# A change to a kernel

A Trainium2 kernel in raw Bass. Each change is traced through the code before it is run; then its result is given, and at the end why.

## The inputs

From the reference program:

~~~python
D_MODEL = 1024
BATCH = 1
SEQ = 1024
DEPTH = 2
DEC_BATCH = 8
DEC_SEQ = 4
PAST_LEN = 1024
PAGE_SIZE = 128
N_MIXERS = 2
N_SWA_LAYERS = (DEPTH + 1) // 2
N_MLA_LAYERS = DEPTH // 2
SWA_HEADS = 16
SWA_KV_HEADS = 4
SWA_GROUP = SWA_HEADS // SWA_KV_HEADS
SWA_HEAD_DIM = 64
WINDOW = 128
SWA_BLOCK = WINDOW
MLA_HEADS = 16
MLA_Q_LORA = 384
MLA_KV_LORA = 256
MLA_NOPE = 64
MLA_ROPE = 32
MLA_V = 64
MLA_Q_BLOCK = 128
ROPE_THETA = 10000.0
N_GROUPS = 8
EXPERTS_PER_GROUP = 8
N_EXPERTS = N_GROUPS * EXPERTS_PER_GROUP
TOP_K = 2
D_EXPERT = 256
MOE_BLOCK = 128
RMS_EPS = 1e-6
NEG_INF = -1e30
kernel_name = 'hybrid_swa_mla_hmoe_step'
~~~

The reference program's inputs, by name, type and shape:

~~~text
x_prompt: float32 [1, 1024, 1024]
x_sample: float32 [8, 4, 1024]
cache_swa_k: float32 [1, 8, 128, 4, 64]
cache_swa_v: float32 [1, 8, 128, 4, 64]
cache_mla_latent: float32 [1, 80, 128, 256]
cache_mla_krope: float32 [1, 80, 128, 32]
page_table: int32 [8, 8]
norm_attn: float32 [2, 1024]
norm_ffn: float32 [2, 1024]
norm_final: float32 [1024]
swa_w_qkv: float32 [1, 1024, 1536]
swa_b_qkv: float32 [1, 1536]
swa_sinks: float32 [1, 16]
swa_w_o: float32 [1, 1024, 1024]
swa_b_o: float32 [1, 1024]
mla_w_dqkv: float32 [1, 1024, 672]
mla_norm_q: float32 [1, 384]
mla_norm_kv: float32 [1, 256]
mla_w_uq: float32 [1, 384, 1536]
mla_w_uk: float32 [1, 256, 16, 64]
mla_w_uv: float32 [1, 256, 16, 64]
mla_w_o: float32 [1, 1024, 1024]
moe_w_group: float32 [2, 1024, 8]
moe_b_group: float32 [2, 8]
moe_w_expert: float32 [2, 1024, 64]
moe_b_expert: float32 [2, 64]
moe_w_gate: float32 [2, 64, 1024, 256]
moe_w_up: float32 [2, 64, 1024, 256]
moe_w_down: float32 [2, 64, 256, 1024]
~~~

## The kernel

This version passes the check below. Parts that the changes do not touch are left out, as marked.

~~~python
from contextlib import ExitStack
import numpy as np
import concourse.bass as bass
from concourse import mybir
F32 = mybir.dt.float32
I32 = mybir.dt.int32
ACT = mybir.ActivationFunctionType
ALU = mybir.AluOpType
AX = mybir.AxisListType
P = 128
D = 1024
SEQ = 1024
NB = 8
NT = 4
NS = NB * NT
# ... lines 16 to 19 left out
HEADS = 16
KVH = 4
GRP = HEADS // KVH
HD = 64
WIN = 128
QKV = (HEADS + 2 * KVH) * HD
KVW = KVH * HD
# ... lines 27 to 33 left out
PAGES = 8
# ... lines 35 to 37 left out
DE = 256
# ... lines 39 to 45 left out
NEG = -1e30
SLOPES = [2.0 ** (-8.0 * h / HEADS) for h in range(1, HEADS + 1)]
PAD_ROW = 4096
def shape_constants():
# ... lines 50 to 55 left out
    first = np.where(ok & (k >= WIN), -dist, NEG)
# ... lines 57 to 110 left out
    def __init__(self, eng, sem, per_tile=0):
        self.eng, self.sem, self.per_tile, self.base, self.n = eng, sem, per_tile, 0, 0
    def tile(self, t):
        self.base, self.n = t * self.per_tile, 0
    def link(self, ins):
        self.n += 1
        ins.then_inc(self.sem, 1)
        self.eng.wait_ge(self.sem, self.base + self.n)
# ... lines 119 to 122 left out
class Phase:
# ... lines 124 to 130 left out
    def sb(self, name, shape, dt=F32):
        return self.stack.enter_context(self.nc.sbuf_tensor(self.tag + name, shape, dt))
    def ps(self, name, shape, dt=F32):
        return self.stack.enter_context(self.nc.psum_tensor(self.tag + name, shape, dt))
# ... lines 135 to 139 left out
def swa_attention_phase(nc, io, dram, cst, space, outer):
    ident = cst["ident"]
    oT_all = space["oT"]
    PAIRS = HEADS // 2
    NU = PAIRS * PT
    with ExitStack() as stack:
# ... lines 146 to 154 left out
        vc = c.sb("vc", [P, NB, KVW])
# ... lines 156 to 158 left out
        ps_t = c.ps("ps_t", [P, 512])
        ps_q = c.ps("ps_q", [P, 512])
        ps_s = c.ps("ps_s", [P, 2, 2, 512])
        ps_p = c.ps("ps_p", [P, 4, P])
        ps_o = c.ps("ps_o", [P, 4, P])
        with ExitStack() as inner:
# ... lines 165 to 178 left out
            pT = c.sb("pT", [P, 2, 2, 2, 2, P])
            nm, den, tmp, esink = (c.sb(n, [P, HEADS]) for n in ("nm", "den", "tmp", "esink"))
# ... lines 181 to 192 left out
            pT_made, pT_done, o_made, o_done = (c.sem(n) for n in ("pT_made", "pT_done", "o_made", "o_done"))
            es_in, es_done, rden_done = c.sem("es_in"), c.sem("es_done"), c.sem("rden_done")
            chain, kv_out = c.sem("chain"), c.sem("kv_out")
            block = inner.enter_context(nc.Block(no_gpsimd_drain=True))
# ... lines 197 to 206 left out
            def _(eng):
# ... lines 208 to 243 left out
            def _(eng):
# ... lines 245 to 270 left out
            def _(eng):
# ... lines 272 to 287 left out
                def turned(key, t):
                    eng.wait_ge(t_made, rounds[key, t] + 1)
                    src = ps_t[:].rearrange("p (c j) -> p c j", c=4)
                    if key[0] == "r":
                        if t or key == "r1":
                            wait_if(eng, o_done, 2 * t + int(key[1]) - 1)
                        dst = rdB[:, int(key[1])]
                    elif key[0] == "k":
                        dst = kT[:, t % 3]
                    else:
                        a = 4 * int(key[1])
                        dst = hT[:, t % 2, a:a + 4] if key[0] == "h" else qT[:, t % 2, a:a + 4]
# ... lines 300 to 356 left out
            def _(eng):
# ... lines 358 to 377 left out
                def kv_parts(t):
# ... lines 379 to 384 left out
                    if t == PT - 1:
                        eng.tensor_tensor(klast[:, 0, :], ps_q[:, 0:KVW], bias[:, D:D + KVW], ALU.add).then_inc(klast_done, 1)
                    eng.tensor_tensor(v[:, t % 3, :], ps_q[:, KVW:], bias[:, D + KVW:], ALU.add).then_inc(kv_done, 1)
                    eng.tensor_tensor(kdup[:], k4(ps_q[:, 0:KVW]), k4(bias[:, D:D + KVW]), ALU.add).then_inc(kv_done, 1)
                def sample_out():
# ... lines 390 to 394 left out
                    eng.tensor_tensor(klast[0:NS, 1, :], ps_q[2 * NS:3 * NS, 0:KVW], bias[0:NS, D:D + KVW], ALU.add).then_inc(klast_done, 1)
                    eng.wait_ge(o_made, 4 * (PT - 2))
                    eng.tensor_tensor(v[0:NS, PT % 3, :], ps_q[2 * NS:3 * NS, KVW:], bias[0:NS, D + KVW:], ALU.add).then_inc(kv_done, 1)
                def recips(t, half):
# ... lines 399 to 405 left out
                    eng.tensor_copy(rdw[:, half], tmp[:, a:a + 8].unsqueeze(2).to_broadcast([P, 8, HD])).then_inc(rden_done, 1)
                def rows_out(t, half):
                    eng.wait_ge(t_done, rounds[f"r{half}", t] + 1)
                    eng.wait_ge(o_made, 4 * t + 2 * half + 2)
                    eng.tensor_tensor(oT_all[:, 4 * half:4 * half + 4, P * t:P * t + P], ps_o[:], rdB[:, half], ALU.mult).then_inc(o_done, 1)
# ... lines 411 to 419 left out
                for m in range(NU):
# ... lines 421 to 425 left out
                    for j in range(2):
                        eng.scalar_tensor_tensor(out=s[:, u, j, :], in0=dist[:, kind, :], scalar=SLOPES[2 * i + j],
                                                 in1=ps_s[:, u, j, 0:2 * WIN], op0=ALU.mult, op1=ALU.add).then_inc(chain, 1)
# ... lines 429 to 433 left out
                    eng.sem_inc(s_done, 1)
                    if i % 4 == 3:
                        a = 2 * i - 6
                        ch.link(eng.tensor_tensor(tmp[:, a:a + 8], nm[:, a:a + 8], sink[:, a:a + 8], ALU.add))
                        eng.sem_inc(es_in, 1)
# ... lines 439 to 459 left out
            def _(eng):
# ... lines 461 to 533 left out
                def values(n):
                    t, g = n // KVH, n % KVH
                    eng.wait_ge(pT_done, 2 * n + 2)
                    wait_if(eng, o_done, n // 2)
# ... lines 538 to 544 left out
                    ins.then_inc(o_made, 1)
# ... lines 546 to 562 left out
                for t in range(PT):
                    step = 0
                    for i in range(PAIRS):
# ... lines 566 to 573 left out
                        for _ in range(SHARE[i]):
# ... lines 575 to 592 left out
        swa_sample_attention(nc, io, dram, cst, oT_all, space["w_o"], stack, q, klast, v, sink, (kc, vc, sbias, owner, cache_in), ps_t, ps_q, ps_s, ps_p, ps_o)
def swa_sample_attention(nc, io, dram, cst, oT_all, w_o, stack, q, klast, v, sink, cached, ps_t, ps_q, ps_s, ps_p, ps_o):
    ident = cst["ident"]
    NK = WIN + NT
    kc, vc, bias, owner, cache_in = cached
    with ExitStack() as inner:
        c = Phase(nc, inner, "b_")
        vn = c.sb("vn", [NT, NB, KVW])
        sinkr = c.sb("sinkr", [P, 1])
        picked = c.sb("picked", [P, HEADS])
        qs = c.sb("qs", [P, NB, 2, 32])
        kT = c.sb("kT", [P, NB, 2, NK])
        s = c.sb("s", [P, NB, NK])
        nm, den, es, rden = (c.sb(n, [P, NB]) for n in ("nm", "den", "es", "rden"))
        pT = c.sb("pT", [P, NB, P])
        pnT = c.sb("pnT", [NT, NB, P])
        o = c.sb("o", [P, NB, HD])
        vn_in, outs, wo_in = c.sem("vn_in"), c.sem("outs"), c.sem("wo_in")
        (q_made, q_done, kn_done, kT_made, kT_done, s_made, nm_done, es_done, p_done, pT_made, pT_done, o_made, o_done, oT_made, copied,
         chain) = (c.sem(n) for n in ("q_made", "q_done", "kn_done", "kT_made", "kT_done", "s_made", "nm_done", "es_done", "p_done",
# ... lines 613 to 619 stand in the diff
                eng.dma_start(vn[:, b, :], v[NT * b:NT * b + NT, PT % 3, :]).then_inc(vn_in, 16)
            for n in range(2):
                for k in range(0, KC, 2):
                    cols = slice(512 * n, 512 * n + 512)
                    eng.dma_start(w_o[:, k:k + 2, cols], io["swa_w_o"][0].rearrange("(c p) n -> p c n", p=P)[:, k:k + 2, cols]).then_inc(wo_in, 16)
            for name, src, new in (("k", "cache_swa_k", klast[:, 1, :]), ("v", "cache_swa_v", v[:, PT % 3, :])):
                dst = io[f"o_swa_{name}_sample"][0].rearrange("b w g d -> b w (g d)")
                eng.dma_start(dst[:, 0:WIN - NT, :], io[src][0].rearrange("b w g d -> b w (g d)")[:, NT:, :]).then_inc(outs, 16)
                for b in range(NB):
                    eng.dma_start(dst[b, WIN - NT:, :], new[NT * b:NT * b + NT, :]).then_inc(outs, 16)
            eng.wait_ge(outs, 16 * 2 * (1 + NB))
            eng.wait_ge(wo_in, 16 * KC)
        @block.scalar
        def _(eng):
# ... lines 634 to 643 stand in the diff
            ch.link(eng.memset(qs[:], 0.0))
            eng.wait_ge(q_made, 1)
            for g in range(KVH):
                r = slice(HD * (g % 2), HD * (g % 2) + HD)
                src = flat[0:HD, NS * GRP * g:NS * GRP * (g + 1)].rearrange("p (j b t) -> p b j t", j=GRP, b=NB)
                eng.tensor_copy(qs[r, :, g // 2, 0:GRP * NT].rearrange("p b (j t) -> p b j t", j=GRP), src).then_inc(q_done, 1)
            eng.wait_ge(q_made, 2)
            for g in range(KVH):
                r = slice(HD * (g % 2), HD * (g % 2) + HD)
                src = ps_p[0:HD, 0, NS * g:NS * g + NS].rearrange("p (b t) -> p b t", b=NB)
# ... lines 654 to 660 stand in the diff
                eng.wait_ge(s_made, n + 1)
# ... lines 662 to 670 stand in the diff
                                (ps_t[:] if half else ps_p[:].rearrange("p a j -> p (a j)"))).then_inc(pT_done, 1)
                eng.tensor_copy(pnT[:, 4 * half:4 * half + 4].rearrange("p b r -> p (b r)"), (flat if half else ps_q[:])[0:NT]).then_inc(pT_done, 1)
# ... lines 673 to 692 stand in the diff
            for g in range(KVH):
                ins = eng.transpose(ps_p[0:HD, 0, NS * g:NS * g + NS], klast[0:NS, 1, HD * g:HD * g + HD], ident[0:NS, 0:NS])
            ins.then_inc(q_made, 1)
            eng.wait_ge(cache_in, 64)
            for n in range(4):
                for i in range(4):
                    ins = eng.transpose(banks[n][:, P * i:P * i + P], kc[:, 2 * n + i // 2, P * (i % 2):P * (i % 2) + P], ident[:])
                ins.then_inc(kT_made, 1)
            eng.wait_ge(q_done, KVH)
            eng.wait_ge(kn_done, KVH)
            for b in range(NB):
                if b % 3 == 0:
                    eng.wait_ge(kT_done, min(4, b // 2 + 2))
                a = (b % 3) * NK
                for g in range(KVH):
                    r = slice(HD * (g % 2), HD * (g % 2) + HD)
# ... lines 709 to 714 stand in the diff
                    eng.wait_ge(p_done, b + 1)
                    eng.transpose((ps_t[:] if half else ps_p[:].rearrange("p a j -> p (a j)"))[:, P * i:P * i + P], s[:, b, 0:WIN], ident[:])
                    ins = eng.transpose((flat if half else ps_q[:])[0:NT, P * i:P * i + P], s[:, b, WIN:], ident[:])
                ins.then_inc(pT_made, 1)
            eng.wait_ge(vn_in, 16 * NB)
# ... lines 720 to 733 stand in the diff
    ORDER = [0, PT] + list(range(1, PT))
    oT_all, xr, w_o, misc = space["oT"], space["xr"], space["w_o"], space["misc"]
    x = xr[:, 0:2 * D].rearrange("p (s d) -> p s d", s=2)
    gain = xr[:, 2 * D:3 * D]
    x1 = misc[:, 0:2 * D].rearrange("p (s d) -> p s d", s=2)
    b_out, junk = misc[:, 2 * D:3 * D], misc[:, 3 * D:4 * D]
    b_o = io["swa_b_o"]
    with ExitStack() as stack:
        c = Phase(nc, stack, f"m{layer}_")
        w = space["ring"]
        wr = c.sb("wr", [P, KC, NG + NE])
        b_r = c.sb("b_r", [P, NG + NE])
# ... lines 746 to 813 left out
        rows = lambda name: dram[name].rearrange("(t p) d -> t p d", p=P)
        prompt = io["x_prompt"][0].rearrange("(t p) d -> t p d", p=P)
        block = stack.enter_context(nc.Block(no_gpsimd_drain=True))
# ... lines 817 to 826 left out
        def _(eng):
            def load_gate_up(k):
                for s in range(2):
                    for n, src in enumerate((wg, wu)):
                        eng.dma_start(w[:, k % RING, s, n, :], src[2 * k + s]).then_inc(gu_in[k % RING], 16)
# ... lines 832 to 837 left out
            def load_x(i):
                t = ORDER[i]
                if layer:
                    src = rows("x_attn")[t]
                else:
                    src = dram["x0"] if t == PT else prompt[t]
                eng.dma_start(x[:, i % 2, :], src).then_inc(x_in[i % 2], 16)
            def overflow(j):
                for s in range(2):
                    e = eng.value_load(over_i[0:1, bass.ds(j + s * OVPAIRS, 1)], min_val=0, max_val=NE - 1)
                    for n, src in enumerate((wg, wu, wd)):
                        eng.dma_start(w[:, EPAIRS % RING, s, n, :], src[e]).then_inc(v_w_in, 16)
# ... lines 850 to 874 left out
        def _(eng):
            def gather(k):
                if k >= 3:
                    eng.wait_ge(xT_made, k - 2)
                eng.indirect_dma_start(out=xg[:, k % 3, :], out_offset=None, in_=dram["normed"],
                                       in_offset=bass.IndirectOffsetOnAxis(ap=toks_i[:, k:k + 1], axis=0),
                                       bounds_check=SEQ + NS - 1, oob_is_err=False).then_inc(xg_in[k % 3], 16)
            def gather_over(tok):
                eng.indirect_dma_start(out=xo[:], out_offset=None, in_=dram["normed"],
                                       in_offset=bass.IndirectOffsetOnAxis(ap=tok, axis=0),
                                       bounds_check=SEQ + NS - 1, oob_is_err=False).then_inc(v_x_in, 16)
            def overflow(j):
# ... lines 887 to 891 left out
                eng.indirect_dma_start(out=dram["expert_rows"], out_offset=bass.IndirectOffsetOnAxis(ap=row, axis=0),
                                       in_=y[:, 0, :], in_offset=None,
                                       bounds_check=2 * (SEQ + NS) - 1, oob_is_err=False).then_inc(v_y_out, 16)
# ... lines 895 to 906 left out
            for k in range(EPAIRS):
# ... lines 908 to 914 left out
                eng.indirect_dma_start(out=dram["expert_rows"], out_offset=bass.IndirectOffsetOnAxis(ap=rows_i[:, k:k + 1], axis=0),
                                       in_=y[:, k % 2, :], in_offset=None,
                                       bounds_check=2 * (SEQ + NS) - 1, oob_is_err=False).then_inc(y_out[k % 2], 16)
# ... lines 918 to 922 left out
        def _(eng):
# ... lines 924 to 931 left out
            def hoT_out(i):
                eng.wait_ge(hoT_made, i + 1)
                eng.copy(xT[:, 0], ps_x[:].rearrange("p (c j) -> p c j", c=KC)).then_inc(hoT_done, 1)
            for i, t in enumerate(ORDER):
# ... lines 936 to 944 left out
                eng.dma_start(rows("x_ffn")[t], x1[:, sl, :]).then_inc(x1_out[sl], 16)
# ... lines 946 to 948 left out
                eng.dma_start(rows("normed")[t], y[:, sl, :]).then_inc(h_out[sl], 16)
# ... lines 950 to 953 left out
            def xT_out(k):
# ... lines 955 to 957 left out
                eng.copy(xT[:, k % 2], ps_x[:].rearrange("p (c j) -> p c j", c=KC)).then_inc(xT_done, 1)
# ... lines 959 to 1000 left out
        def _(eng):
# ... lines 1002 to 1249 left out
        def _(eng):
# ... lines 1251 to 1314 left out
            def keep_busy(n):
                for _ in range(n):
                    eng.transpose(ps_v[:, 0:P], ident[:], ident[:])
# ... lines 1318 to 1404 left out
def mla_projection_phase(nc, io, dram, cst, gates, cT, krT, c_sample, w_uv, first, first_at, qT_out):
    ident = cst["ident"]
# ... lines 1407 to 1410 left out
    with ExitStack() as stack:
# ... lines 1412 to 1414 left out
        c.sb("first", [P, FIRST])
# ... lines 1416 to 1431 left out
        ps_t = c.ps("ps_t", [P, D])
        ps_a = c.ps("ps_a", [P, 2, 512])
# ... lines 1434 to 1443 left out
        rows = lambda name: dram[name].rearrange("(t p) d -> t p d", p=P)
# ... lines 1445 to 1450 left out
        block = stack.enter_context(nc.Block(no_gpsimd_drain=True))
        @block.sync
        def _(eng):
# ... lines 1454 to 1473 left out
        def _(eng):
# ... lines 1475 to 1488 left out
        def _(eng):
            eng.activation(table_row[:], cst["ones"][:, 0:1], ACT.Sqrt)
            qh = dram["q_heads"].rearrange("h d (t p) -> t d h p", p=P)
            def norm(i):
                sl = i % 2
                eng.wait_ge(x2_done, i + 1)
                eng.dma_start(rows("x_attn")[ORDER[i]], x[:, sl, :]).then_inc(x2_out[sl], 16)
# ... lines 1496 to 1499 left out
            def hT_out(i):
                eng.wait_ge(hT_made, i + 1)
                wait_if(eng, a_made, i)
                eng.copy(hT[:], ps_t[:].rearrange("p (c j) -> p c j", c=KC)).then_inc(hT_done, 1)
            def latents_in(i):
                eng.wait_ge(a_made, i + 1)
                wait_if(eng, c_done, i)
                if ORDER[i] == PT:
                    for j in range(4):
                        eng.copy(a[0:NS, CA * j:CA * j + CA], ps_a[NS * j:NS * j + NS, 0, 0:CA]).then_inc(a_done, 1)
                else:
                    eng.copy(a[:, 0:512], ps_a[:, 0, :]).then_inc(a_done, 1)
                    eng.copy(a[:, 512:DQ], ps_a[:, 1, 0:KB]).then_inc(a_done, 1)
# ... lines 1513 to 1521 left out
            def latents_out(i):
# ... lines 1523 to 1525 left out
                eng.copy(cqT[:, :, 0:r], ps_c[:, 0:QL].rearrange("p (c j) -> p c j", c=3)[:, :, 0:r]).then_inc(cT_done, 1)
                eng.copy(krT[NOPE:QD, place(i)], ps_c[0:ROPE, QL:QL + r]).then_inc(cT_done, 1)
                for k in range(2):
                    eng.copy(cT[:, k, place(i)], ps_a[:, 1, KB + P * k:KB + P * k + r]).then_inc(cT_done, 1)
# ... lines 1530 to 1538 left out
            def qT_copy(i, half):
# ... lines 1540 to 1543 left out
                eng.copy(qT[:, 8 * half:8 * half + 8, 0:r], ps_t[0:QD, :].rearrange("p (h j) -> p h j", h=8)[:, :, 0:r]).then_inc(qT_done, 1)
# ... lines 1545 to 1574 left out
        def _(eng):
# ... lines 1576 to 1590 left out
            def rotate(i, src, dst, heads, out_sem):
# ... lines 1592 to 1600 left out
                eng.sem_inc(out_sem, 1)
# ... lines 1602 to 1632 left out
        @block.tensor
        def _(eng):
            def h_turn(i):
                eng.wait_ge(h_done, i + 1)
                wait_if(eng, qT_done, 2 * i - 4)
                for k in range(KC):
                    ins = eng.transpose(ps_t[:, P * k:P * k + P], h[:, k::KC], ident[:])
                ins.then_inc(hT_made, 1)
            def latents(i, n):
# ... lines 1642 to 1646 left out
                for k in range(KC):
                    ins = eng.matmul(ps_a[:, n, 0:width], hT[:, k, :], w[:, k, 512 * n:512 * n + width], start=k == 0, stop=k == KC - 1)
                if n:
                    ins.then_inc(a_made, 1)
            def latents_sample(i):
                eng.wait_ge(hT_done, i + 1)
                eng.wait_ge(w_in, 32)
                for k in range(KC):
                    for j in range(4):
                        ins = eng.matmul(ps_a[NS * j:NS * j + NS, 0, 0:CA], hT[:, k, 0:NS], w[:, k, CA * j:CA * j + CA],
# ... lines 1657 to 1674 left out
            def c_turn(i):
                r, sl = count(i), i % 2
                eng.wait_ge(c_done, i + 1)
                eng.wait_ge(a_done, a_total(i))
                wait_if(eng, cT_done, 4 * i)
                for k in range(3):
                    eng.transpose(ps_c[:, P * k:P * k + r], cq[0:r, P * k:P * k + P], ident[0:r, 0:r])
                eng.transpose(ps_c[0:ROPE, QL:QL + r], kr[0:r, sl, :], ident[0:r, 0:r])
                for k in range(2):
                    ins = eng.transpose(ps_a[:, 1, KB + P * k:KB + P * k + r], ckv[0:r, sl, P * k:P * k + P], ident[0:r, 0:r])
                ins.then_inc(cT_made, 1)
            def q_turn(i, half):
                r = count(i)
                eng.wait_ge(qr_done, i + 1)
                eng.wait_ge(hT_done, min(i + 3, T))
                wait_if(eng, qT_done, 2 * i + half)
# ... lines 1691 to 1696 stand in the diff
                    latents_sample(i)
                else:
                    latents(i, 0)
                    if i >= 2:
                        q_turn(i - 2, 0)
                    latents(i, 1)
                if i >= 2:
                    q_turn(i - 2, 1)
                if i == 1:
                    eng.wait_ge(wq_in, 16 * 3)
                    queries_sample(0)
                elif i:
                    queries(i - 1, (0,))
                if i + 1 < T:
                    h_turn(i + 1)
                if i >= 2:
                    queries(i - 1, (1, 2))
                c_turn(i)
            queries(T - 1, (0,))
            q_turn(T - 2, 0)
# ... lines 1717 to 1724 stand in the diff
    UNITS = [(g, n, s) for g in range(2) for n in GROUPS[g] for s in range(2)]
# ... lines 1726 to 1732 stand in the diff
        return len([b for b in BIG if b < m])
    def blocks(n, a, b):
        if n >= 6:
            return slice(n - 6 + 2 * a, n - 6 + 2 * b - 1, 2)
        if n <= 1:
            return slice(16 + n + 2 * a, 16 + n + 2 * b - 1, 2)
        return slice(n - 2 + 4 * a, n - 2 + 4 * b - 3, 4)
    def bank(n, s):
        return 512 if n < 4 and s else 0
    def products(g):
        if g:
            return [[(4 * t + max(0, t - 2), 4 * t + 4, max(0, t - 2), t == 0, t == PT - 3)] for t in range(6)]
# ... lines 1745 to 1749 left out
    with ExitStack() as stack:
        c = Phase(nc, stack, "h_")
        v = c.sb("v", [P, PT, HEADS * HD])
        qT = c.sb("qT", [QD, 2, 2, SEQ])
        kT = c.sb("kT", [QD, 2, 2, SEQ])
        p = c.sb("p", [P, 2, SEQ])
        pT = [c.sb("pT0", [P, 2, 20, P]), c.sb("pT1", [P, 2, 24, P])]
        nm = c.sb("nm", [P, NU])
        den = c.sb("den", [P, 2, 4, 2])
        rden = c.sb("rden", [P, 2, 4, 2])
        rdw = c.sb("rdw", [P, 2, 4, 2, HD])
        rdB = c.sb("rdB", [P, 2, 512])
        ps_s = c.ps("ps_s", [P, 2, SEQ])
        ps_p = c.ps("ps_p", [P, SEQ])
# ... lines 1764 to 1766 left out
        (v_made, v_done, kn_made, kn_done, s_made, nm_done, p_done, pT_half, pT_made, pT_done, pT2_done, rden_done, rd_made, rd_done,
         chain) = (
            c.sem(n) for n in ("v_made", "v_done", "kn_made", "kn_done", "s_made", "nm_done", "p_done", "pT_half",
                               "pT_made", "pT_done", "pT2_done", "rden_done", "rd_made", "rd_done", "chain"))
        o_made, o_done = c.sems("o_made", 2), c.sems("o_done", 2)
        block = stack.enter_context(nc.Block())
        @block.sync
        def _(eng):
            eng.dma_start(wk[:], io["mla_w_uk"][0].rearrange("(c p) h d -> p c (h d)", p=P)).then_inc(wk_in, 16)
            for b in range(2):
                for s in range(2):
                    eng.dma_start(kT[NOPE:QD, b, s, :], krT[NOPE:QD, 0:SEQ]).then_inc(rot_in, 16)
            eng.wait_ge(qT_out, 16 * TILES)
            for cc in range(PAIRS):
                if cc >= 2:
                    eng.wait_ge(s_made, NU * (cc - 1))
                eng.dma_start(qT[:, cc % 2], dram["q_heads"][2 * cc:2 * cc + 2, :, 0:SEQ].rearrange("h d s -> d h s")).then_inc(q_in[cc % 2], 16)
                if cc == 1:
                    qh = dram["q_heads"]
                    for s in range(2):
                        eng.dma_start(ahead["qn"][NOPE * s:NOPE * s + NOPE], qh[s::2, 0:NOPE, SEQ:SEQ + NS].rearrange("h d r -> d h r")).then_inc(ahead_in, 16)
                        eng.dma_start(ahead["qr"][NOPE * s:NOPE * s + ROPE], qh[:, NOPE:QD, SEQ:SEQ + NS].rearrange("h d r -> d h r")).then_inc(ahead_in, 16)
# ... lines 1789 to 1791 left out
        @block.scalar
        def _(eng):
            for t in range(PT):
                eng.wait_ge(v_made, t + 1)
                eng.copy(v[:, t, :], ps_s[:, t % 2, :]).then_inc(v_done, 1)
            def keys_out(cc, half):
                cols = slice(512 * half, 512 * half + 512)
                eng.wait_ge(kn_made, 2 * cc + half + 1)
                eng.copy(kT[0:NOPE, cc % 2, 0, cols], ps_s[0:NOPE, half, 512:]).then_inc(kn_done, 1)
            def exps(m):
                g, n, s = UNITS[m % NU]
                width = P * (n + 1)
                eng.wait_ge(nm_done, m + 1)
# ... lines 1805 to 1810 left out
            def probs_out(m):
# ... lines 1812 to 1816 left out
                wait_if(eng, o_made[g], m // NU)
                b = min(n + 1, 4)
                at = bank(n, s)
                eng.copy(pT[g][:, s, blocks(n, 0, b), :], ps_p[:, at:at + P * b].rearrange("p (t j) -> p t j", j=P)).then_inc(pT_done, 1)
            def recips_out(r):
                eng.wait_ge(rd_made, r + 1)
                if r >= 2:
                    eng.wait_ge(o_done[r % 2], r // 2)
                eng.copy(rdB[:, r % 2, :], ps_s[:, 0, 512:]).then_inc(rd_done, 1)
# ... lines 1826 to 1840 left out
        @block.vector
        def _(eng):
            ch = Chain(eng, chain)
            def keys_out(cc, half):
                cols = slice(512 * half, 512 * half + 512)
                eng.wait_ge(kn_made, 2 * cc + half + 1)
                eng.tensor_copy(kT[0:NOPE, cc % 2, 1, cols], ps_s[NOPE:P, half, 512:]).then_inc(kn_done, 1)
            def probs_out(m):
# ... lines 1849 to 1852 left out
                wait_if(eng, o_made[g], m // NU)
                eng.tensor_copy(pT[g][:, s, blocks(n, 4, n + 1), :],
                                ps_p[:, 512:P * n + P].rearrange("p (t j) -> p t j", j=P)).then_inc(pT2_done, 1)
            def recips(r):
                eng.wait_ge(p_done, 8 * r + 8)
                wait_if(eng, rd_made, r - 1)
                ch.link(eng.reciprocal(rden[:, r % 2], den[:, r % 2]))
                eng.tensor_copy(rdw[:, r % 2], rden[:, r % 2].unsqueeze(3).to_broadcast([P, 4, 2, HD])).then_inc(rden_done, 1)
            def rows_out(r):
                cc, g = r // 2, r % 2
                eng.wait_ge(rd_done, r + 1)
                eng.wait_ge(o_made[g], cc + 1)
                if g:
                    eng.tensor_tensor(oT_all[:, cc, 2 * P:6 * P], ps_o[:, 1, :], rdB[:, 1, :], ALU.mult).then_inc(o_done[1], 1)
                else:
                    ch.link(eng.tensor_tensor(oT_all[:, cc, 6 * P:SEQ], ps_o[:, 0, 0:2 * P], rdB[:, 0, 0:2 * P], ALU.mult))
                    eng.tensor_tensor(oT_all[:, cc, 0:2 * P], ps_o[:, 0, 2 * P:], rdB[:, 0, 2 * P:], ALU.mult).then_inc(o_done[0], 1)
            keys_out(0, 0)
            keys_out(0, 1)
            for m in range(NU * PAIRS):
                cc, u = m // NU, m % NU
                g, n, s = UNITS[u]
                width = P * (n + 1)
                eng.wait_ge(s_made, m + 1)
                ch.link(eng.tensor_tensor(ps_s[:, m % 2, P * n:width], ps_s[:, m % 2, P * n:width], cst["causal"][:], ALU.add))
                eng.tensor_reduce(nm[:, u:u + 1], ps_s[:, m % 2, 0:width], AX.X, ALU.max, negate=True).then_inc(nm_done, 1)
                if m:
# ... lines 1880 to 1886 stand in the diff
                if u == 8 and cc:
                    rows_out(2 * cc - 1)
            probs_out(NU * PAIRS - 1)
            rows_out(2 * PAIRS - 2)
            recips(2 * PAIRS - 1)
            rows_out(2 * PAIRS - 1)
        @block.tensor
        def _(eng):
            for t in range(PT):
                if t >= 2:
                    eng.wait_ge(v_done, t - 1)
                for n in range(2):
                    for k in range(2):
                        ins = eng.matmul(ps_s[:, t % 2, 512 * n:512 * n + 512], cT[:, k, P * t:P * t + P], w_uv[:, k, 512 * n:512 * n + 512],
                                         start=k == 0, stop=k == 1)
                ins.then_inc(v_made, 1)
            def keys(cc, half):
                for k in range(2):
                    ins = eng.matmul(ps_s[:, half, 512:], wk[:, k, P * cc:P * cc + P], cT[:, k, 512 * half:512 * half + 512],
                                     start=k == 0, stop=k == 1)
                ins.then_inc(kn_made, 1)
            def scores(m):
# ... lines 1909 to 1921 left out
                for a in range(0, P * (n + 1), 512):
                    b = min(a + 512, P * (n + 1))
                    ins = eng.matmul(ps_s[:, m % 2, a:b], qT[:, cc % 2, s, P * n:P * n + P], kT[:, cc % 2, s, a:b], start=True, stop=True)
                ins.then_inc(s_made, 1)
            def turn(m):
                g, n, s = UNITS[m % NU]
                at = bank(n, s)
                after_small = m > 0 and UNITS[(m - 1) % NU][1] < 4
                eng.wait_ge(p_done, m + 1)
                if at:
# ... lines 1932 to 1936 left out
                for t in range(n + 1):
# ... lines 1938 to 1942 left out
                    ins = eng.transpose(ps_p[:, at + P * t:at + P * t + P], p[:, m % 2, P * t:P * t + P], ident[:])
                ins.then_inc(pT_made, 1)
            def recips_turn(r):
                eng.wait_ge(rden_done, r + 1)
                for i in range(4):
                    ins = eng.transpose(ps_s[:, 0, 512 + P * i:512 + P * i + P], rdw[:, r % 2, i].rearrange("p s d -> p (s d)"), ident[:])
                ins.then_inc(rd_made, 1)
            def values(r, i):
                cc, g = r // 2, r % 2
                if i == 0:
                    eng.wait_ge(pT_done, 8 * r + 8)
                    eng.wait_ge(pT2_done, bigs(8 * r + 8))
                    wait_if(eng, o_done[g], cc)
# ... lines 1956 to 1965 left out
                if i == 5:
                    ins.then_inc(o_made[g], 1)
# ... lines 1968 to 1992 left out
def mla_sample_phase(nc, io, dram, cst, cT, krT, c_sample, oT_all, w_uv, w_uk, ahead, w_o):
# ... lines 1994 to 1996 left out
    ident = cst["ident"]
# ... lines 1998 to 2002 left out
    with ExitStack() as stack:
# ... lines 2004 to 2017 left out
        nm, den, rden = (c.sb(n, [P, 3]) for n in ("nm", "den", "rden"))
        pT = c.sb("pT", [P, PAGES, P])
        pnT = c.sb("pnT", [NS, P])
        ol = c.sb("ol", [P, KVL])
        olT = c.sb("olT", [P, 2, HEADS, NB, NT])
        ps_a = c.ps("ps_a", [P, 2, 512])
        ps_s = c.ps("ps_s", [P, SEQ])
        ps_p = c.ps("ps_p", [P, SEQ])
# ... lines 2026 to 2029 left out
        (wT_made, wT0_done, wT1_done, ql_made, ql_done, t_made, tA_done, tD_done, s_made, sn_done, p_done, pT_made, pA_done, pD_done,
         o_made, o_done, oT_made, oT_done, y_made, y_done, chain, den_done) = (c.sem(n) for n in (
             "wT_made", "wT0_done", "wT1_done", "ql_made", "ql_done", "t_made", "tA_done", "tD_done", "s_made", "sn_done", "p_done",
             "pT_made", "pA_done", "pD_done", "o_made", "o_done", "oT_made", "oT_done", "y_made", "y_done", "chain", "den_done"))
        block = stack.enter_context(nc.Block(no_gpsimd_drain=True))
# ... lines 2035 to 2039 left out
        def load_pages(eng, odd, page_in):
            for b in range(NB):
# ... lines 2042 to 2045 left out
                if b >= 6:
                    eng.wait_ge(o_made, (b - 6) // 2 + 1)
# ... lines 2048 to 2051 left out
        def _(eng):
            load_pages(eng, 0, even_in)
        @block.gpsimd
        def _(eng):
            load_pages(eng, 1, odd_in)
        @block.scalar
        def _(eng):
# ... lines 2059 to 2061 left out
            def latents_out(i, groups):
                for g in groups:
                    j, k = g // 6, (g - 6 if g >= 6 else g)
                    eng.wait_ge(t_made, TURNED * i + g + 1)
                    eng.copy(cpT[:, j, :, 256 * k:256 * k + 256], ps_a[:, g % 2, :].rearrange("p (c j) -> p c j", c=2)).then_inc(tA_done, 1)
            eng.wait_ge(wT_made, 2)
            eng.copy(w_ukT[:, 4:8].rearrange("p h c j -> p (h c j)"), ps_p[:]).then_inc(wT1_done, 1)
            latents_out(0, (0, 1, 2, 3, 6, 7, 8, 9))
            for i in range(BP):
# ... lines 2071 to 2079 left out
                eng.activation(p[:, 0:SEQ], ps_s[:], ACT.Exp, bias=nm[:, 2:3], accum_out=den[:, 0:1]).then_inc(p_done, 1)
                eng.activation(p[:, SEQ:], sn[:], ACT.Exp, bias=nm[:, 2:3], accum_out=den[:, 1:2]).then_inc(p_done, 1)
                eng.wait_ge(pT_made, 2 * i + 1)
                wait_if(eng, o_made, i)
                eng.copy(pT[:, 0:4, :].rearrange("p a r -> p (a r)"), ps_p[:, 0:512]).then_inc(pA_done, 1)
# ... lines 2085 to 2088 left out
        def _(eng):
# ... lines 2090 to 2093 left out
            eng.tensor_copy(w_ukT[:, 0:4].rearrange("p h c j -> p (h c j)"), ps_a[:].rearrange("p a b -> p (a b)")).then_inc(wT0_done, 1)
# ... lines 2095 to 2098 left out
            for k in range(2):
                for s in range(2):
                    src = ps_s[:, 512 * s + 256 * k:512 * s + 256 * k + 256].rearrange("p (c b t) -> p c b t", c=HEADS // 2, b=NB)
                    ch.link(eng.tensor_copy(qlat[:, k].rearrange("p b (c s) t -> p s c b t", s=2)[:, s], src))
            eng.sem_inc(ql_done, 1)
            def rope_out(i):
                for half in range(2):
                    eng.wait_ge(t_made, TURNED * i + 5 + half)
                    eng.tensor_copy(rpT[:, 512 * half:512 * half + 512], ps_a[0:QD, half, :]).then_inc(tD_done, 1)
            rope_out(0)
            for i in range(BP):
# ... lines 2110 to 2114 left out
                eng.sem_inc(sn_done, 1)
# ... lines 2116 to 2133 left out
        def _(eng):
# ... lines 2135 to 2141 left out
            for cc in range(HEADS // 2):
                if cc == 4:
                    eng.wait_ge(wT1_done, 1)
                for k in range(2):
                    for s in range(2):
                        r = slice(NOPE * s, NOPE * s + NOPE)
                        at = 512 * s + 256 * k + NS * cc
# ... lines 2149 to 2233 left out
def final_phase(nc, io, dram, cst, gates, space):
    ident = cst["ident"]
    T = TILES
    count = lambda t: NS if t == PT else P
    with ExitStack() as stack:
# ... lines 2239 to 2248 left out
        block = stack.enter_context(nc.Block())
# ... lines 2250 to 2252 left out
        def _(eng):
# ... lines 2254 to 2256 left out
            for t in range(T):
                r = count(t)
                eng.wait_ge(y_done, t + 1)
                dst = io["o_y_sample"].rearrange("b t d -> (b t) d") if t == PT else prompt[t]
# ... lines 2261 to 2263 left out
        def _(eng):
# ... lines 2265 to 2272 left out
        def _(eng):
# ... lines 2274 to 2293 left out
        def _(eng):
# ... lines 2295 to 2311 left out
def reserve_rows(nc, outer, layer):
    right = lambda n, sh: outer.enter_context(nc.sbuf_tensor(n, sh, F32, side="right"))
    return {"oT": right(f"oT_all{layer}", [P, KC, ROWS])}
def reserve_projection(nc, outer, space, layer):
    space["w_o"] = outer.enter_context(nc.sbuf_tensor(f"w_o{layer}", [P, KC, D], F32, side="right"))
def reserve_norms(nc, outer, space, layer):
    right = lambda n, sh: outer.enter_context(nc.sbuf_tensor(n, sh, F32, side="right"))
# ... lines 2319 to 2327 left out
def reserve_ring(nc, outer, space, layer):
    outer.enter_context(nc.sbuf_tensor(f"first{layer}", [P, 2 * 3 * KC * DE], F32, side="right"))
# ... lines 2330 to 2336 left out
def build(nc, io):
    dram = {
        "x0": nc.dram_tensor("x0", (P, D), F32).ap(),
        "x_attn": nc.dram_tensor("x_attn", (ROWS, D), F32).ap(),
# ... lines 2341 to 2346 left out
    with ExitStack() as stack:
        c = Phase(nc, stack, "")
        cst = {
            "ident": c.sb("ident", [P, P]), "before": c.sb("before", [P, P]), "iota": c.sb("iota", [P, P]),
# ... lines 2351 to 2356 left out
        for layer in range(2):
            with ExitStack() as outer:
# ... lines 2359 to 2374 left out
                first, first_at = reserve_ring(nc, outer, space, layer)
# ... lines 2376 to 2398 left out
~~~

## The check

Each version is built for the chip and then run in the instruction-level simulator with its race detector on. The run must end, and the outputs must be finite and agree with the reference within bounds. A version can fail by a data race, a semaphore race, a deadlock, NaN or inf, wrong values, a read of memory that it has not written, or a refusal by the build. The simulator fills memory that was never written with NaN and refuses most reads of bytes that still belong to an earlier tile. The race detector takes semaphore waits and drains, with what follows from them, as order. Queue order serves between TensorE's matmuls and transposes, except in the row-tile case below; on another engine it does not order a compute instruction's write after an earlier compute instruction's read, whatever the distance. It also counts as data races, when nothing orders them, two engines on one PSUM bank and 32-partition quadrant, reads included; two matmuls from different row tiles of one tiling mode into one bank and quadrant; and two Pool instructions in which different Q7 cores both read or both write the same 16 partitions, the cores being counted from each operand's start partition. A wait on an engine's compute instruction covers its earlier compute instructions. Most reads of SBUF or PSUM bytes last written under another tensor's name are refused, padding included.

## Change 1, to the kernel above

~~~diff
--- before.py
+++ after.py
@@ -613,7 +613,14 @@
                                       "pT_made", "pT_done", "o_made", "o_done", "oT_made", "copied", "chain"))
         flat = ps_o[:].rearrange("p a j -> p (a j)")
         banks = [ps_s[:, n // 2, n % 2, :] for n in range(4)]
-        block = inner.enter_context(nc.Block())
+        rows = banks[3].rearrange("p (b w) -> p b w", b=NB)
+        def rows_out(copy, odd):
+            for j in range(2):
+                for cc in range(2):
+                    src = ps_p[HD * odd:HD * odd + HD].rearrange("p b (g r) -> p g b r", g=KVH)[:, :, :, 2 * NT * cc + NT * j:2 * NT * cc + NT * j + NT]
+                    dst = oT_all[HD * j:HD * j + HD, cc::2, SEQ:SEQ + NS].rearrange("p g (b o t) -> p o g b t", o=2, t=NT)[:, odd]
+                    copy(dst, src).then_inc(copied, 1)
+        block = inner.enter_context(nc.Block(no_gpsimd_drain=True))
         @block.sync
         def _(eng):
             for b in range(NB):
@@ -634,10 +641,12 @@
             for n in range(4):
                 eng.wait_ge(kT_made, n + 1)
                 eng.copy(kT[:, 2 * n:2 * n + 2, :, 0:WIN], banks[n].rearrange("p (b g w) -> p b g w", b=2, g=2)).then_inc(kT_done, 1)
-            eng.wait_ge(nm_done, 1)
             for b in range(NB):
+                eng.wait_ge(nm_done, b // 3 + 1)
                 eng.activation(s[:, b, :], s[:, b, :], ACT.Exp, bias=nm[:, b:b + 1], accum_out=den[:, b:b + 1]).then_inc(p_done, 1)
             eng.activation(es[:], es[:], ACT.Exp).then_inc(es_done, 1)
+            eng.wait_ge(oT_made, 1)
+            rows_out(eng.copy, 1)
         @block.vector
         def _(eng):
             ch = Chain(eng, chain)
@@ -654,7 +663,6 @@
                 eng.tensor_copy(kT[r, :, g // 2, WIN:], src).then_inc(kn_done, 1)
             ch.link(eng.tensor_tensor(picked[:], sink[:], owner[:], ALU.mult))
             ch.link(eng.tensor_reduce(sinkr[:], picked[:], AX.X, ALU.add))
-            ch.link(eng.memset(oT_all[:, :, SEQ + NS:], 0.0))
             for n in range(3):
                 nb = min(3, NB - 3 * n)
                 at = slice(3 * n, 3 * n + nb)
@@ -662,9 +670,10 @@
                 ch.link(eng.tensor_tensor(s[:, at, :], banks[n][:, 0:nb * NK].rearrange("p (b k) -> p b k", b=nb),
                                           bias[:].unsqueeze(1).to_broadcast([P, nb, NK]), ALU.add))
                 ch.link(eng.tensor_reduce(nm[:, at], s[:, at, :], AX.X, ALU.max, negate=True))
-            ch.link(eng.tensor_scalar(es[:], nm[:], sinkr[:], 0.0, ALU.add, ALU.min))
-            ch.link(eng.tensor_scalar(nm[:], es[:], sinkr[:], None, ALU.subtract))
-            eng.sem_inc(nm_done, 1)
+                ch.link(eng.tensor_scalar(es[:, at], nm[:, at], sinkr[:], 0.0, ALU.add, ALU.min))
+                ch.link(eng.tensor_scalar(nm[:, at], es[:, at], sinkr[:], None, ALU.subtract))
+                eng.sem_inc(nm_done, 1)
+            ch.link(eng.memset(oT_all[:, :, SEQ + NS:], 0.0))
             for half in range(2):
                 eng.wait_ge(pT_made, half + 1)
                 eng.tensor_copy(pT[:, 4 * half:4 * half + 4].rearrange("p b r -> p (b r)"),
@@ -673,20 +682,20 @@
             eng.wait_ge(es_done, 1)
             ch.link(eng.tensor_tensor(den[:], den[:], es[:], ALU.add))
             ch.link(eng.reciprocal(rden[:], den[:]))
-            eng.wait_ge(o_made, 1)
-            for g in range(KVH):
-                r = slice(32 * g, 32 * g + 32)
-                src = ps_s[r].rearrange("p x y (b w) -> p (x y b) w", b=2)[:, :, HD * g:HD * g + HD]
-                eng.tensor_tensor(o[r], src, rden[r].unsqueeze(2).to_broadcast([32, NB, HD]), ALU.mult).then_inc(o_done, 1)
+            for half in range(2):
+                at = slice(4 * half, 4 * half + 4)
+                eng.wait_ge(o_made, half + 1)
+                eng.tensor_tensor(o[:, at, :], rows[:, at, :], rden[:, at].unsqueeze(2).to_broadcast([P, 4, HD]), ALU.mult).then_inc(o_done, 1)
             eng.wait_ge(oT_made, 1)
-            for odd in range(2):
-                for j in range(2):
-                    for cc in range(2):
-                        src = ps_p[HD * odd:HD * odd + HD].rearrange("p b (g r) -> p g b r", g=KVH)[:, :, :, 2 * NT * cc + NT * j:2 * NT * cc + NT * j + NT]
-                        dst = oT_all[HD * j:HD * j + HD, cc::2, SEQ:SEQ + NS].rearrange("p g (b o t) -> p o g b t", o=2, t=NT)[:, odd]
-                        eng.tensor_copy(dst, src).then_inc(copied, 1)
+            rows_out(eng.tensor_copy, 0)
         @block.tensor
         def _(eng):
+            def keep_busy(n):
+                for _ in range(n):
+                    eng.transpose(ps_t[:, 0:P], ident[:], ident[:])
+            def o_turn(n):
+                eng.wait_ge(o_done, n // 2 + 1)
+                return eng.transpose(ps_p[:, n, :], o[:, 2 * n:2 * n + 2, :].rearrange("p b d -> p (b d)"), ident[:])
             for h in range(HEADS):
                 ins = eng.transpose(flat[0:HD, NS * h:NS * h + NS], q[0:NS, HD * h:HD * h + HD], ident[0:NS, 0:NS])
             ins.then_inc(q_made, 1)
@@ -709,6 +718,7 @@
                     ins = eng.matmul(banks[b // 3][32 * g:32 * g + 32, a:a + NK], qs[r, b, g // 2, :], kT[r, b, g // 2, :], start=True, stop=True)
                 if b in (2, 5, 7):
                     ins.then_inc(s_made, 1)
+            keep_busy(12)
             for half in range(2):
                 for i in range(4):
                     b = 4 * half + i
@@ -720,14 +730,16 @@
             for b in range(NB):
                 if b % 4 == 0:
                     eng.wait_ge(pT_done, b // 2 + 2)
-                out = banks[b // 2][:, KVW * (b % 2):KVW * (b % 2) + KVW]
-                eng.matmul(out, pT[:, b, :], vc[:, b, :], start=True, stop=False)
-                ins = eng.matmul(out, pnT[:, b, :], vn[:, b, :], start=False, stop=True)
-            ins.then_inc(o_made, 1)
-            eng.wait_ge(o_done, KVH)
-            for n in range(4):
-                ins = eng.transpose(ps_p[:, n, :], o[:, 2 * n:2 * n + 2, :].rearrange("p b d -> p (b d)"), ident[:])
-            ins.then_inc(oT_made, 1)
+                for mine, keys, first in ((pT, vc, True), (pnT, vn, False)):
+                    for g in range(KVH):
+                        ins = eng.matmul(rows[32 * g:32 * g + 32, b, :], mine[:, b, 32 * g:32 * g + 32], keys[:, b, HD * g:HD * g + HD],
+                                         start=first, stop=not first)
+                if b % 4 == 3:
+                    ins.then_inc(o_made, 1)
+            for n in range(3):
+                o_turn(n)
+            o_turn(3).then_inc(oT_made, 1)
+            keep_busy(8)
 def tail_phase(nc, io, dram, cst, layer, space, lg, gates):
     ident = cst["ident"]
     T = TILES
@@ -1691,6 +1703,10 @@
                 for hh in range(8):
                     ins = eng.transpose(ps_t[0:QD, P * hh:P * hh + r], q[0:r, 8 * half + hh, :], ident[0:r, 0:r])
                 ins.then_inc(qT_made, 1)
+            def keep_busy(n):
+                for _ in range(n):
+                    eng.transpose(ps_a[:, 0, 0:P], ident[:], ident[:])
+            keep_busy(24)
             h_turn(0)
             for i in range(T):
                 if ORDER[i] == PT:
@@ -1717,8 +1733,10 @@
             queries(T - 1, (1,))
             q_turn(T - 2, 1)
             queries(T - 1, (2,))
+            keep_busy(22)
             q_turn(T - 1, 0)
             q_turn(T - 1, 1)
+            keep_busy(14)
 def mla_prompt_phase(nc, io, dram, cst, cT, krT, oT_all, w_uv, wk, ahead, qT_out):
     GROUPS = ((7, 0, 6, 1), (5, 2, 4, 3))
     PLACE = {6: 0, 7: 1, 0: 2, 1: 3, 2: 0, 3: 1, 4: 2, 5: 3}
@@ -1726,7 +1744,7 @@
     NU = len(UNITS)
     PAIRS = HEADS // 2
     KEYS_AT, RD_AT = (8, 9), (4, 12)
-    VALUES_AT = (1, 2, 3, 4, 6, 7)
+    VALUES_AT = (0, 1, 2, 3, 4, 7)
     ident = cst["ident"]
     BIG = [m for m in range(NU * PAIRS) if UNITS[m % NU][1] >= 4]
     def bigs(m):
@@ -1880,7 +1898,7 @@
                     probs_out(m - 1)
                 if u - 1 in KEYS_AT and cc + 1 < PAIRS:
                     keys_out(cc + 1, KEYS_AT.index(u - 1))
-                if u % 8 == 2 and m > 2:
+                if u % 8 == 3 and m > 3:
                     recips(m // 8 - 1)
                 if u == 0 and cc:
                     rows_out(2 * cc - 2)
~~~

### Trace

**Step 1. The diff, hunk by hunk.**
- H1: `rows` is a new view of `banks[3]` = `ps_s[:, 1, 1, :]`, shape [128, 8, 64], one bank. `rows_out` reads `ps_p`, writes `oT_all` and increments `copied`. The block becomes `no_gpsimd_drain=True`.
- H2 (ScalarE): the wait on `nm_done` moves into the loop as `b // 3 + 1`. After `oT_made`, ScalarE runs `rows_out(eng.copy, 1)`.
- H3, H4 (VectorE): `es` and `nm` are computed per group of three, with three increments of `nm_done`. The `oT_all` memset moves behind that loop.
- H5 (VectorE): `o` is formed from `rows` in two halves, each after its own `o_made` count. `rows_out` runs for `odd=0` only.
- H5 (TensorE): `keep_busy` transposes into `ps_t[:, 0:P]`, and `o_turn` waits on `o_done`.
- H6: `keep_busy(12)` follows the score matmuls.
- H7: the value matmuls become per-group column tiles into `rows`. `o_made` is incremented at b=3 and b=7. `keep_busy(8)` ends the program.
- H8, H9: `keep_busy` writes `ps_a[:, 0, 0:P]` in `mla_projection_phase`.
- H10, H11: `VALUES_AT` changes, and `recips` moves from u%8==2 to u%8==3.

**Step 2. `nm_done`, `es` and `s`.** VectorE increments `nm_done` after the linked ops of n=0, 1 and 2. ScalarE waits for 1 at b=0..2, for 2 at b=3..5 and for 3 at b=6, 7. The columns match `at` (0:3, 3:6, 6:8). Does the `es` Exp start before all of `es` is written? It follows the wait for 3 at b=6, which comes after the last `es[:, at]` link. While ScalarE works on `s[:, 0:3]`, VectorE writes `s[:, 3:6]`, which are other SBUF bytes. This closes on `eng.wait_ge(nm_done, b // 3 + 1)`.

**Step 3. The moved memset.** It writes columns `SEQ + NS:`, and both `rows_out` calls write `SEQ:SEQ + NS`. The ranges are disjoint, so no order is needed.

**Step 4. `keep_busy(12)` into `ps_t`.** The printed reader of `ps_t` in this block is VectorE's copy at half 1, behind `pT_made` ≥ 2. The real transposes follow the dummy ones in TensorE queue order. The Trainium skill (PSUM — Partial Sum Buffer) states that matmuls start and complete in program order, so the real data lands last. Last readers from the previous phase lie behind a block boundary whose lines are left out.

**Step 5. The first write into `rows`.** The earlier reader of `banks[3]` is ScalarE's copy for n=3, which brings `kT_done` to 4. TensorE waits `min(4, b // 2 + 2)`, which is 4 at b=6. The score matmuls use `banks[0..2]` only. That read is finished before the value matmuls begin.

**Step 6. The accumulation groups in `rows`.** For each b, four `start=True` matmuls go to quadrants 0 to 3, columns 64b..64b+63, and four `start=False` matmuls follow. Each start clears the bits of its own quadrant only, and group b is closed before b+1 starts. The shapes are lhsT [128, 32] with rhs [128, 64], then lhsT [4, 32] with rhs [4, 64]. All operands start at partition 0, so there is one row position. The sums are sound.

**Step 7. VectorE's read of `rows` against TensorE's later writes.** The lines, run by hand:
- TensorE, b=0: `wait_ge(pT_done, 2)`. Matmuls for b=0..3 write columns 0..255 of the bank in all four quadrants. `o_made` becomes 1.
- TensorE, b=4: `wait_ge(pT_done, 4)`. Matmuls for b=4..7 write columns 256..511 of the same bank. `o_made` becomes 2.
- VectorE, half 0: `wait_ge(o_made, 1)`, then a read of `rows[:, 0:4, :]`, columns 0..255 on 128 partitions. `o_done` becomes 1.

Is that read ordered against the writes of b=4..7? The only wait TensorE makes before b=4 is `pT_done` ≥ 4. VectorE's four `pT`/`pnT` copies supply that count, and they precede the read in VectorE's program, so the wait does not cover the read. TensorE's first wait on `o_done` is in `o_turn(0)`, after b=7. In the other direction, VectorE has waited for `o_made` ≥ 1 and `es_done`, neither of which follows the matmuls of b=4..7.

`banks[3]` is 512 fp32 per partition, exactly one 2 KiB bank. The Trainium skill (PSUM — Partial Sum Buffer) states that two engines on one bank and quadrant collide even at disjoint columns, and the check counts this as a data race. The earlier code read `ps_s` only after the single `o_made` that followed b=7. Finding: a TensorE write and a VectorE read of one bank and quadrant with no order between them, on every schedule.

**Step 8. `o_turn` and `ps_p`.** n=0 and 1 wait for `o_done` ≥ 1 and read `o[:, 0:4]`. n=2 and 3 wait for 2 and read `o[:, 4:8]`. The earlier reader of `ps_p`, VectorE's `pT` copy at half 0, is covered by `pT_done` ≥ 2. The counts agree.

**Step 9. The two `rows_out` calls.** VectorE reads `ps_p` partitions 0..63 (quadrants 0, 1), and ScalarE reads 64..127 (quadrants 2, 3). Both wait for `oT_made` ≥ 1. Different quadrants of one bank are allowed. The destinations differ in the `o` index, so the bytes are disjoint. `copied` still totals 8, and no printed line waits on it. ScalarE may read PSUM and write SBUF.

**Step 10. `keep_busy(8)`.** It overwrites `ps_t[:, 0:P]`, whose reader is VectorE's copy at half 1, covered by `pT_done` ≥ 4 at b=4. No engine reads `ps_t` afterwards in this block. The printed block has no GpSimd program, so dropping its drain leaves no GpSimd work of this block undrained.

**Step 11. `keep_busy` in `mla_projection_phase`.** The 24 opening transposes precede every `latents` matmul, whose `start=k == 0` overwrites them. The later 22 and 14 write bank 0 of `ps_a`. ScalarE's read of it in `latents_in(T-1)` is covered by `wait_ge(a_done, a_total(i))` in `c_turn`. `latents_out` reads `ps_a[:, 1, …]`, the other bank. Whether `queries` uses `ps_a` lies in lines left out.

**Step 12. `VALUES_AT` and `recips`.** `recips(r)` now runs at m=11, 19, …, one unit later, with r = 0, 1, …, as before. It still comes ahead of `RD_AT` = (4, 12). `values(r, 0)` waits for `pT_done` ≥ 8r+8 and now stands at slot 0. Its position relative to `turn` and `probs_out`, and the writes to `den`, are in lines left out, so no finding is drawn.

**Step 13. Weighing.** The build has no printed ground for refusal, since the new matmul shapes resemble the column-tiled score matmuls and fit one bank. The fault of step 7 sits in layer 0, ahead of anything in steps 11 and 12, and it follows from the absence of any wait between the two accesses, whatever the timing. The run is expected to stop on a PSUM bank conflict between VectorE's read of `rows[:, 0:4, :]` and TensorE's matmuls for b=4..7.

Verdict before the run: it fails with a data race (chance of passing: 4 in 100).

### Result

The version failed with a data race.

~~~text
PsumBankConflict: PSUM bank conflict (core 0): DVE READ(a_ps_s) and the earlier PE WRITE(a_ps_s) both use PSUM bank 5, partitions 0-31, and nothing orders them: the earlier instruction is PE instruction #1097 and engine DVE is only synchronized with PE instructions through #1088.
Prior Instruction I-3770 :  PE Matmult out=[dt.float32@a_ps_s_set+1856:[[2048, 32], [1, 64]]] in=[dt.float32@a_vc_set+1280:[[2048, 128], [1, 64]], dt.float32@b_pT_set+640:[[1024, 128], [1, 32]]] start_tensor_calc=True stop_tensor_calc=False tile_size=(128, 32) tile_position=(0, 0) 
Current Instruction I-3607 : DVE TensorTensor wait:S[b_o_made]>=1 out=[dt.float32@b_o_set:[[512, 128], [1, 256]]] in=[dt.float32@a_ps_s_set+1536:[[2048, 128], [1, 256]], dt.float32@b_rden_set:[[8, 128], [1, 4], [0, 64]]] op=AluOpType.mult  update:S[b_o_done]++1
~~~

## Trying a fix

Step 7 found this fault: DVE's read from offset 1536 waits only for `b_o_made` >= 1, which covers PE through #1088, while PE #1097 at 1856 (b=5) writes bank 5. The second half needs its own bank; `banks[2]` is free by then, and the overlap stays.

~~~diff
--- before.py
+++ after.py
@@ -614,5 +614,5 @@
         flat = ps_o[:].rearrange("p a j -> p (a j)")
         banks = [ps_s[:, n // 2, n % 2, :] for n in range(4)]
-        rows = banks[3].rearrange("p (b w) -> p b w", b=NB)
+        rows = ps_s[:, 1].rearrange("p x (b w) -> p x b w", w=HD)
         def rows_out(copy, odd):
             for j in range(2):
@@ -686,5 +686,5 @@
                 at = slice(4 * half, 4 * half + 4)
                 eng.wait_ge(o_made, half + 1)
-                eng.tensor_tensor(o[:, at, :], rows[:, at, :], rden[:, at].unsqueeze(2).to_broadcast([P, 4, HD]), ALU.mult).then_inc(o_done, 1)
+                eng.tensor_tensor(o[:, at, :], rows[:, half, 0:4, :], rden[:, at].unsqueeze(2).to_broadcast([P, 4, HD]), ALU.mult).then_inc(o_done, 1)
             eng.wait_ge(oT_made, 1)
             rows_out(eng.tensor_copy, 0)
@@ -733,5 +733,5 @@
                 for mine, keys, first in ((pT, vc, True), (pnT, vn, False)):
                     for g in range(KVH):
-                        ins = eng.matmul(rows[32 * g:32 * g + 32, b, :], mine[:, b, 32 * g:32 * g + 32], keys[:, b, HD * g:HD * g + HD],
+                        ins = eng.matmul(rows[32 * g:32 * g + 32, b // 4, b % 4, :], mine[:, b, 32 * g:32 * g + 32], keys[:, b, HD * g:HD * g + HD],
                                          start=first, stop=not first)
                 if b % 4 == 3:
~~~

b=0..3 now write `banks[2]` and b=4..7 `banks[3]`, so the half-0 read shares no bank with later matmuls. The new risk is the score read of `banks[2]`; VectorE makes it before the copies counted by `pT_done` >= 2, so TensorE's wait covers it. No count or space changes. What remains is a hidden fault in `VALUES_AT` or the `ps_a` fillers, whose surroundings are left out; a pass is likely. Chance of passing: 80 in 100.

The patched version passed the check.

The run confirms that the reported conflict is gone and that no other fault stops the check; the patched version was not run on a chip. The patch cures the fault: half 0 now lies in `banks[2]`, so its read can still overlap the matmuls of b=4..7. It gives up no part of the change. Waiting for `o_made` ≥ 2 before both halves would also order the read, but would lose that overlap. No hunk was tested alone.

## Why change 1 failed

The deciding rule, in the check and the Trainium skill (PSUM — Partial Sum Buffer): two engines on one bank and quadrant need an order, even at disjoint columns. Before the change, the single `o_made` followed b=7, so no value matmul was left when VectorE read.

On a chip (not run) nothing prevents the overlap; where it occurs, that page states a collision error and mostly wrong read data.

The trace in hindsight. Step 7 decided it, and it holds: it ran both loops and named the pair the message reports. Steps 4, 11 and 12 rested partly on left-out lines: the block boundary, `queries`, and the placement of `values`. The patched version differs from the failing one only in the lines that define and use `rows`, so those doubts are settled for the simulator's check, not for the chip. The trace named no second fault, and the run showed none.

To carry over. When one completion increment after a matmul loop is split into partial increments so that another engine reads early, check which PSUM bank and quadrant the remaining matmuls write; disjoint columns of the same bank and quadrant still need an order, or a move to another bank or quadrant.
